# A change to a kernel

A Trainium2 kernel in raw Bass. Each change is traced through the code before it is run; then its result is given, and at the end why.

## The inputs

From the reference program:

~~~python
D_MODEL = 1024
BATCH = 1
SEQ = 512
DEPTH = 2
DEC_BATCH = 8
DEC_SEQ = 4
PAST_LEN = 4096
PAGE_SIZE = 128
N_A_LAYERS = DEPTH // 2
N_B_LAYERS = DEPTH - N_A_LAYERS
CONV_WIDTH = 31
D_FF = 4 * D_MODEL
N_HEADS = 8
QK_NOPE_DIM = 128
QK_ROPE_DIM = 64
V_HEAD_DIM = 128
Q_LORA = 768
KV_LORA = 256
ROPE_BASE = 10000.0
Q_BLOCK = 128
RMS_EPS = 1e-6
LN_EPS = 1e-5
ATTN_SCALE = (QK_NOPE_DIM + QK_ROPE_DIM) ** -0.5
kernel_name = 'yoco_conformer_conv_mla_decoder_step'
_drawn_inputs = setup_inputs
def setup_inputs(seed: int = 0) -> dict:
    key = jax.random.key(seed)
    ks = iter(jax.random.split(key, 40))
    f32 = jnp.float32
    n_pages = PAST_LEN // PAGE_SIZE
    n_used = DEC_BATCH * n_pages
    n_phys = (n_used * 5) // 4
    def nrm(shape, scale):
        return jax.random.normal(next(ks), shape, f32) * scale
    def gain(shape):
        return 1.0 + nrm(shape, 0.05)
    na, nbl = N_A_LAYERS, N_B_LAYERS
    d = D_MODEL
    page_table = jax.random.permutation(next(ks), n_phys)[:n_used].reshape(DEC_BATCH, n_pages).astype(jnp.int32)
    return {
        'x_prompt': nrm((BATCH, SEQ, d), 1.0),
        'x_sample': nrm((DEC_BATCH, DEC_SEQ, d), 1.0),
        'state_conv': nrm((na, DEC_BATCH, CONV_WIDTH - 1, d), 0.5),
        'cache_ckv': nrm((n_phys, PAGE_SIZE, KV_LORA), 1.0),
        'cache_kpe': nrm((n_phys, PAGE_SIZE, QK_ROPE_DIM), 1.0),
        'page_table': page_table,
        'g_mix': gain((DEPTH, d)),
        'g_ffn': gain((DEPTH, d)),
        'w_up': nrm((DEPTH, d, D_FF), d ** -0.5),
        'w_down': nrm((DEPTH, D_FF, d), 0.5 * D_FF ** -0.5),
        'w_pw1': nrm((na, d, 2 * d), d ** -0.5),
        'b_pw1': nrm((na, 2 * d), 0.02),
        'w_dw': nrm((na, CONV_WIDTH, d), CONV_WIDTH ** -0.5),
        'b_dw': nrm((na, d), 0.02),
        'g_cln': gain((na, d)),
        'b_cln': nrm((na, d), 0.02),
        'w_pw2': nrm((na, d, d), d ** -0.5),
        'b_pw2': nrm((na, d), 0.02),
        'g_kv_in': gain((d,)),
        'w_dkv': nrm((d, KV_LORA), d ** -0.5),
        'g_ckv': gain((KV_LORA,)),
        'w_kr': nrm((d, QK_ROPE_DIM), d ** -0.5),
        'w_uk': nrm((KV_LORA, N_HEADS, QK_NOPE_DIM), KV_LORA ** -0.5),
        'w_uv': nrm((KV_LORA, N_HEADS, V_HEAD_DIM), KV_LORA ** -0.5),
        'w_dq': nrm((nbl, d, Q_LORA), d ** -0.5),
        'g_q': gain((nbl, Q_LORA)),
        'w_uq': nrm((nbl, Q_LORA, N_HEADS * QK_NOPE_DIM), Q_LORA ** -0.5),
        'w_qr': nrm((nbl, Q_LORA, N_HEADS * QK_ROPE_DIM), Q_LORA ** -0.5),
        'w_o': nrm((nbl, N_HEADS * V_HEAD_DIM, d), (N_HEADS * V_HEAD_DIM) ** -0.5),
        'g_final': gain((d,)),
    }
def setup_inputs(seed=0):
    import zlib
    import numpy as np
    out = dict(_drawn_inputs(seed))
    spreads = {}
    factors = {'cache_ckv': 2.77,
     'cache_kpe': 5.254,
     'b_pw1': 2.716,
     'b_cln': 4.382,
     'b_pw2': 2.711,
     'g_q': 8.0}
    for name, (base, spread) in spreads.items():
        noise = np.random.default_rng([zlib.crc32(name.encode()), seed]).standard_normal(out[name].shape)
        drawn = base * np.exp(spread * noise) if base else spread * noise
        out[name] = __import__('jax').numpy.asarray(drawn.astype(out[name].dtype))
    for name, factor in factors.items():
        out[name] = (out[name] * factor).astype(out[name].dtype)
    return out
~~~

## The kernel

This version passes the check below. Parts that the changes do not touch are left out, as marked.

~~~python
from contextlib import ExitStack
import concourse.bass as bass
import numpy as np
from concourse import mybir
F32 = mybir.dt.float32
F32R = mybir.dt.float32r
I32 = mybir.dt.int32
ALU = mybir.AluOpType
ACT = mybir.ActivationFunctionType
AX = mybir.AxisListType
P = 128
D = 1024
DC = D // P
NP = 512
NB, NT = 8, 4
NS = NB * NT
T = NP + NS
HALF = T // 2
KH = DC // 2
# ... lines 20 to 26 left out
SB = 32
GROUPS = P // SB
# ... lines 29 to 36 left out
NH = 8
ROPE = 64
QL, KL = 768, 256
QC, KC = QL // P, KL // P
PAST, PAGE = 4096, 128
PAGES = PAST // PAGE
RPC = 8
# ... lines 44 to 58 stand in the diff
VEC, at = {}, 0
for name, n in (("g_mix0", DC), ("g_ffn0", DC), ("g_kv", DC), ("g_mix1", DC), ("g_ffn1", DC), ("g_final", DC),
                ("b_pw1", 2 * DC), ("b_dw", DC), ("g_cln", DC), ("b_cln", DC), ("b_pw2", DC), ("g_ckv", KC),
                ("g_q", QC), ("w_dw", DC * TAPS)):
    VEC[name] = at
    at += n
NVEC = at
CON, at = {}, 0
# ... lines 67 to 71 left out
    def __init__(self, eng, sem, lag=0, n=0):
        self.eng, self.sem, self.n = eng, sem, n - lag
# ... lines 74 to 80 left out
def plan():
# ... lines 82 to 113 left out
    def rotaries(n):
        units.append(Unit("qr", n, QC, block("qr", n, QC, P), 0))
        uq[0] = block("uq", 2 * n, QC, 2 * P)
# ... lines 117 to 135 left out
        x.after = None if held[x.place] is None else max(held[x.place:x.place + wide] + [units[u - 1].after or 0])
# ... lines 137 to 148 left out
def decoder_program(nc, xT, hist, vecs, diags, cons, rope_tab, rows0, page_table, cache_ckv, cache_kpe, w_pw1, w_pw2, w_up, w_down,
# ... lines 150 to 157 left out
    U_WO = at_u["wo", 0, 0]
# ... lines 159 to 165 left out
    with ExitStack() as ctx:
        def sb(name, shape, dt=F32, to=ctx):
            return to.enter_context(nc.sbuf_tensor(name, shape, dt))
        def sem(name):
            return ctx.enter_context(nc.semaphore(name))
        x = sb("x", [P, DC, T])
        shift_mem = ExitStack()
        shifted = sb("shifted", [P, SLOTS, GROUPS, SPAN], F32, shift_mem)
        shift_mem.close()
# ... lines 175 to 186 stand in the diff
        rows = sb("rows", [P, NB, CPS], I32)
        pt, r0 = sb("pt", [P, NB], I32), sb("r0", [P, CPS], I32)
        tap_mem = ExitStack()
        tap = sb("tap", [P, NB, NT, TAPS], F32, tap_mem)
        acc2 = sb("acc2", [P, T], F32, tap_mem)
        early_ones = sb("early_ones", [P, P], F32, tap_mem)
        tap_mem.close()
        wuv = sb("wuv", [P, KC, NH, P])
        ps = ctx.enter_context(nc.psum_tensor("ps", [P, 8, 512], F32))
# ... lines 196 to 233 left out
        smp_mem = ExitStack()
        nat0, kp0 = sb("nat0", [P, RPC * KL], F32, smp_mem), sb("kp0", [P, RPC * ROPE], F32, smp_mem)
        ss = sb("ss", [P, SK], F32, smp_mem)
        pts = sb("pts", [P, SETS, P], F32, smp_mem)
        pn = sb("pn", [NS, 2, P], F32, smp_mem)
        sn = sb("sn", [P, 2, NS], F32, smp_mem)
        fold_new = sb("fold_new", [P, SETS, NS], F32, smp_mem)
        fold_w = sb("fold_w", [P, 2, SPB, NS], F32, smp_mem)
        st, nmx = sb("st", [P, SETS, 2], F32, smp_mem), sb("nmx", [P, SETS], F32, smp_mem)
        stn, nmxn = sb("stn", [P, 2, 2], F32, smp_mem), sb("nmxn", [P, 2], F32, smp_mem)
        e_g = sb("e_g", [NS, SETS + 1, SPB, 2], F32, smp_mem)
        e_m, e_d = sb("e_m", [NS, 3], F32, smp_mem), sb("e_d", [NS, SETS + 1, SPB], F32, smp_mem)
        e_w, e_t = sb("e_w", [NS, SETS + 1, SPB], F32, smp_mem), sb("e_t", [NS, SETS + 1, SPB], F32, smp_mem)
# ... lines 247 to 257 stand in the diff
        last_mem = ExitStack()
        xh2, xl2 = sb("xh2", [P, DC, T], F32R, last_mem), sb("xl2", [P, DC, T], F32R, last_mem)
        yo = sb("yo", [P, DC, T], F32, last_mem)
        last_mem.close()
# ... lines 262 to 265 left out
        w_hi, w_lo = sem("w_hi"), sem("w_lo")
# ... lines 267 to 285 left out
        kcopy = sem("kcopy")
        vn_mm, k_hi, v_hi = sem("vn_mm"), sem("k_hi"), sem("v_hi")
        sc_mm, sc_max, pr_exp, pr_out = sem("sc_mm"), sem("sc_max"), sem("pr_exp"), sem("pr_out")
        pt_mm, pt_hi, pt_lo = sem("pt_mm"), sem("pt_hi"), sem("pt_lo")
# ... lines 290 to 296 stand in the diff
        n_mm, n_max, n_exp, n_pt, n_out = (sem(n) for n in ("n_mm", "n_max", "n_exp", "n_pt", "n_out"))
        zeros = sem("zeros")
        e_in, e_diff, e_exp, e_wn, e_fold, e_mm, e_out = (
            sem(n) for n in ("e_in", "e_diff", "e_exp", "e_wn", "e_fold", "e_mm", "e_out"))
# ... lines 301 to 304 left out
        ident = con[:, CON["ident"]:CON["ident"] + P]
# ... lines 306 to 308 left out
        ident32 = ident4[0:NS, :]
# ... lines 310 to 321 left out
            return sq[:, (SQUARES + i) % 2, PARTS[h]]
        def mask_prompt(i):
# ... lines 324 to 333 stand in the diff
        def bank_of(u):
            return 4 if u == 2 else 2 * (units[u].out % 2)
        def acc_of(u):
            return ps[:, bank_of(u):bank_of(u) + 2, 0:HALF]
        TA, TB = slice(0, HALF), slice(HALF, T)
# ... lines 339 to 342 left out
        wsum = wuv[:, :, :, :].rearrange("p c h m -> p (c h m)").rearrange("p (s k m) -> p s k m", s=4, k=KH)
        S1, S2, S3, S4 = range(4)
# ... lines 345 to 351 stand in the diff
        def pe_steps(c):
            return PE_TAPS // GROUPS if c < DC - 1 else STEPS
        def moved(c, s, g):
            n = NP + GROUPS * (pe_steps(c) - 1)
# ... lines 356 to 364 stand in the diff
        TGROUPS = [slice(0, 4 * P), slice(4 * P, 7 * P), slice(7 * P, 10 * P)]
        SBANK = [7, 6, 5, 4]
        RQ, RS, NSC_Q = rstd[:, 0:4], rstd[:, 4:4 + NS], rstd[:, 4 + NS:8 + NS]
        qns = acc[:, 0:NH * NS].rearrange("p (h s) -> p h s", s=NS)
        def weight(w, u):
            un = units[u]
            at = un.place * KH * P
# ... lines 372 to 395 left out
        def _(sp):
# ... lines 397 to 399 left out
            def load(n):
# ... lines 401 to 410 left out
                if name == "kr":
                    parts = [(j * ROPE, w_kr) for j in range(2)]
                elif name[:2] == "up":
                    parts = [(0, w_up[int(name[2])][:, i[0] * D + i[1] * P:i[0] * D + (i[1] + 2) * P])]
                elif name[:4] == "down":
                    parts = [(0, w_down[int(name[4])][i[0] * D:(i[0] + 1) * D, i[1] * P:(i[1] + 2) * P])]
                elif name == "dkv":
                    parts = [(0, w_dkv)]
                else:
                    w = dict(pw2=w_pw2, dq=w_dq, uq=w_uq, qr=w_qr, wo=w_o)[name]
                    parts = [(0, w[:, i * P:i * P + b["cols"]])]
# ... lines 422 to 434 left out
            def first_block(j):
                at = slice(units[j].col * DC, (units[j].col + P) * DC)
# ... lines 437 to 481 left out
        def _(pool):
            pf = nc.gpsimd
            def low(u):
                pool.wait_ge(w_hi, u + 1)
                pf.tensor_tensor(weight(wl, u), weight_raw(u), f32(weight(wh, u)), ALU.subtract).then_inc(w_lo, 1)
            def third_sum(layer, q):
# ... lines 488 to 492 left out
                pf.tensor_tensor(wsum[:, S3, :, :], a11, a21, ALU.subtract).then_inc(w_sum_pool, 1)
            def fourth_sum(layer, q):
                pool.wait_ge(w_sum_dve, 2 * (layer * PAIRS + q) + 2)
                a11, a12, a21, a22 = pair_raw(layer, q)
                pf.tensor_tensor(wsum[:, S4, :, :], a12, wsum[:, S2, :, :], ALU.subtract).then_inc(w_sum_pool, 1)
# ... lines 498 to 514 left out
            low(2)
            low(3)
# ... lines 517 to 524 stand in the diff
            pool.wait_ge(pool_at, CPS)
            for b in range(NB):
                pf.tensor_tensor(rows[:, b, :], rows[:, b, :], r0[:, :], ALU.add).then_inc(pool_at, 1)
# ... lines 528 to 531 left out
            for c in range(DC):
                pool.wait_ge(hi, DC + c + 1)
                pf.tensor_tensor(ml[:, c, :], v[:, c, :], f32(mh[:, c, :]), ALU.subtract).then_inc(lo, 1)
# ... lines 535 to 539 left out
            def gather(j):
                if j >= CB:
                    pool.wait_ge(ko_mm, 1 + (j - CB) // 2 + 1)
                at = rows[:, j // CPS, j % CPS:j % CPS + 1]
                pf.indirect_dma_start(latents(j), None, ck, bass.IndirectOffsetOnAxis(ap=at, axis=0)
                                      ).then_inc(c_in[j % CB], 16)
                pf.indirect_dma_start(rotaries(j), None, kk, bass.IndirectOffsetOnAxis(ap=at, axis=0)
                                      ).then_inc(c_in[j % CB], 16)
            for u in range(LD[0] + DC, U_WO):
                low(u)
                if u == UK[NH - 1]:
                    pool.wait_ge(pool_at, CPS + NB)
                    pool.wait_ge(mm, PROJ[NH - 1] + 1)
                    gather(0)
# ... lines 554 to 571 stand in the diff
        @block.scalar
        def _(act):
            af = nc.scalar
# ... lines 575 to 577 left out
            def load_roots():
                af.activation(eps[:, 2:3], eps[:, 0:1], ACT.Sqrt).then_inc(act_at, 1)
                own()
            def high(u):
# ... lines 582 to 595 left out
                af.activation(weight(wh, u), weight_raw(u), ACT.Copy).then_inc(w_hi, 1)
# ... lines 597 to 599 left out
            def split_hi(dst, a, scale=1.0):
                af.activation(dst, a, ACT.Copy, scale=scale).then_inc(hi, 1)
            nsq = [0]
            def square(a):
                lo_sq()
                af.activation(sq[:, nsq[0] % 2, :], a, ACT.Square).then_inc(sq_out, 1)
                nsq[0] += 1
            def root_of(dim, e=0, to=None):
                root_in()
                af.activation(halves(to or rstd[:, :]), SUMS, ACT.Sqrt, bias=eps[:, e:e + 1],
                              scale=1.0 / dim).then_inc(root, 1)
# ... lines 611 to 749 left out
            for part in (slice(0, 64), slice(64, P)):
                at = slice(0, 2) if part.start == 0 else slice(2, 4)
                split_hi(kr[part, at, :], kv[part, KC, 0:NP].unsqueeze(1).to_broadcast([64, 2, NP]))
            af.activation(k_new[:, :, :], kv[:, :, NP:T], ACT.Copy).then_inc(kcopy, 1)
# ... lines 754 to 759 left out
            def rotary_split(n):
                src_()
# ... lines 762 to 776 stand in the diff
                act.wait_ge(mm, PROJ[h] + 1)
                split_hi(halves(xh[:, QC + 1, :]), acc_of(PROJ[h]))
            def keys_high(h):
                ahead(UK[h])
                act.wait_ge(mm, UK[h] + 1)
                af.activation(knh[:, :], ps[:, 2 * (UK[h] % 2), :], ACT.Copy).then_inc(k_hi, 1)
            def values_high(n, a):
# ... lines 784 to 786 left out
                af.activation(vv[:, n % 2, 0, 2 * a:2 * a + 2, :].rearrange("p a b -> p (a b)"),
                              ps[:, 2 * (u % 2), :], ACT.Copy).then_inc(v_hi, 1)
            max_, pt_, pv_ = Seq(act, sc_max), Seq(act, pt_mm), Seq(act, pv_mm)
            def queries_s():
                act.wait_ge(qa_mm, 1)
# ... lines 792 to 803 stand in the diff
                    p = pr[:, POFF[i]:POFF[i] + P * (i + 1)]
                    af.activation(p, p, ACT.Exp, bias=stat[:, 0, i:i + 1], scale=-1.0,
                                  accum_out=stat[:, 1, i:i + 1]).then_inc(pr_exp, 1)
# ... lines 807 to 810 left out
            af.activation(v_new[:, :], ps[0:NS, 5, 0:KL], ACT.Copy).then_inc(kcopy, 1)
            root_in()
            af.activation(rstd[:, 0:4 + NS], ps[:, 6, 0:4 + NS], ACT.Sqrt, bias=eps[:, 0:1], scale=1.0 / QL).then_inc(root, 1)
# ... lines 814 to 818 left out
            for h in range(NH):
# ... lines 820 to 828 left out
                for g in range(3):
                    pt_()
                    af.activation(pth[:, TGROUPS[g]], ps[:, 4 + g, 0:TGROUPS[g].stop - TGROUPS[g].start], ACT.Copy).then_inc(pt_hi, 1)
                if h + 1 < NH:
                    if (h + 1) % 2 == 0:
                        rotary_split((h + 1) // 2)
                    keys_high(h + 1)
# ... lines 836 to 842 stand in the diff
                    rotary_samples((h + 1) // 2)
            def weights_out(b):
                act.wait_ge(e_diff, b + 1)
                af.activation(e_w[:, :, :], e_d[:, :, :], ACT.Exp, scale=SCALE).then_inc(e_exp, 1)
            def folded_out(b):
                act.wait_ge(e_mm, b + 1)
                af.activation(os_[:, :, :, NT * b:NT * b + NT].rearrange("p c h t -> p (c h) t"),
# ... lines 850 to 874 stand in the diff
            for c in range(DC):
                new_x(U_WO + c, xh2, "g_ffn1")
            mlp(1, "g_ffn1")
            for c in range(DC - 2):
# ... lines 879 to 882 left out
                af.activation(yo[:, c, :], x[:, c, :], ACT.Copy, scale=V("g_final", c)).then_inc(y_in, 1)
            def last_squared(i, h):
                act.wait_ge(last_in, 2 * h + i + 1)
                af.activation(last_square(i, h), x[:, DC - 2 + i, PARTS[h]], ACT.Square).then_inc(last_sq, 1)
            def last_scaled(i, h):
                c = DC - 2 + i
                af.activation(yo[:, c, PARTS[h]], x[:, c, PARTS[h]], ACT.Copy, scale=V("g_final", c)).then_inc(y_in, 1)
            def last_root(h):
                act.wait_ge(f_mm, 2 * h + 1)
                af.activation(t0[:, PART_ROOTS[h]], PART_SUMS[h], ACT.Sqrt, bias=eps[:, 0:1], scale=1.0 / D).then_inc(f_root, 1)
# ... lines 893 to 903 left out
        def _(dve):
# ... lines 905 to 907 left out
            def link(ins):
                ins.then_inc(dve_at, 1)
                own()
# ... lines 911 to 1092 left out
            def relu(dst, a, scale, sem_=None):
                ins = df.scalar_tensor_tensor(dst, a, 0.0, scale, ALU.max, ALU.mult)
# ... lines 1095 to 1204 left out
            for c in range(KC):
                df.scalar_tensor_tensor(kv[:, c, :], kv[:, c, :], V("g_ckv", c), rk[:, :], ALU.mult, ALU.mult).then_inc(src, 1)
# ... lines 1207 to 1220 left out
            def first_rotary():
                nrot[0] += 4
                dve.wait_ge(mm, QR[0] + 1)
                df.tensor_copy(halves(t0[:, :]), acc_of(QR[0])).then_inc(cos_out, 1)
# ... lines 1225 to 1227 left out
                df.tensor_tensor(t1[:, :], t1[:, :], sin, ALU.mult).then_inc(dve_at, 1)
                df.tensor_tensor(t0[:, :], t0[:, :], cos, ALU.mult).then_inc(dve_at, 1)
                own(2)
                df.tensor_tensor(t0[:, :], t0[:, :], t1[:, :], ALU.add).then_inc(src, 1)
                dve.wait_ge(src, FB * DC + 4)
            def query_scales():
                root_()
# ... lines 1235 to 1241 stand in the diff
                df.tensor_tensor(halves(t0[:, :]), acc_of(u), halves(cos), ALU.mult).then_inc(cos_out, 1)
                dve.wait_ge(rot, nrot[0])
                df.tensor_tensor(t1[:, :], t1[:, :], sin, ALU.mult).then_inc(freed, 1)
                dve.wait_ge(freed, units[u].done)
                dve.wait_ge(cos_out, n + 1)
                df.tensor_tensor(t0[:, :], t0[:, :], t1[:, :], ALU.add).then_inc(src, 1)
                dve.wait_ge(src, FB * DC + 4 + n)
            def rotary_split(n):
                hi_(2)
                nlo[0] += 2
                df.tensor_tensor(xh[64:P, QC, 0:NP], t0[0:64, 0:NP], f32(xh[0:64, QC, 0:NP]), ALU.subtract).then_inc(lo, 1)
                df.tensor_tensor(xl[0:64, QC, 0:NP], t0[64:P, 0:NP], f32(xl[64:P, QC, 0:NP]), ALU.subtract).then_inc(lo, 1)
            def rotary_samples(n):
                df.tensor_tensor(t0[:, NP:T], t0[:, NP:T], RS, ALU.mult).then_inc(rq_out, 1)
            def project(h):
# ... lines 1257 to 1259 left out
                df.tensor_tensor(qns[:, h, :], ps[:, 2 * (u % 2) + 1, HALF - NS:HALF], RS, ALU.mult).then_inc(freed, 1)
# ... lines 1261 to 1264 left out
            def values_low(n, a):
                vhi_()
# ... lines 1267 to 1278 stand in the diff
                for i in (3, 2, 1, 0):
                    sc_()
                    df.tensor_tensor_reduce(out=prob(i), in0=ps[:, SBANK[i], 0:P * (i + 1)], in1=mask_prompt(i), scale=NSC_Q[:, i:i + 1], scalar=BIG,
                                            op0=ALU.add, op1=ALU.min, accum_out=stat[:, 0, i:i + 1]).then_inc(sc_max, 1)
            def normed():
                exp_(4)
                link(df.reciprocal(stat[:, 2, :], stat[:, 1, :]))
                for i in (3, 2, 1, 0):
                    df.tensor_scalar(prob(i), prob(i), stat[:, 2, i:i + 1], None, ALU.mult).then_inc(pr_out, 1)
# ... lines 1288 to 1293 left out
            values_low(0, 1)
            rotary_samples(0)
# ... lines 1296 to 1301 stand in the diff
                    project(h + 1)
                for g in range(3):
# ... lines 1304 to 1306 left out
                if h + 1 < NH:
                    if (h + 1) % 2 == 0:
                        rotary_split((h + 1) // 2)
# ... lines 1310 to 1377 stand in the diff
                new_x(U_WO + c, xl2, xh2, "g_ffn1")
            mlp(1, FB * DC + 3 + NH // 2)
# ... lines 1380 to 1392 left out
            def outputs(h, cs):
                for c in cs:
                    df.tensor_tensor(yo[:, c, PARTS[h]], yo[:, c, PARTS[h]], PART_RSTD[h], ALU.mult).then_inc(y_out, 1)
# ... lines 1396 to 1409 left out
        def _(pe):
            tf = nc.tensor
# ... lines 1412 to 1522 left out
            for j in range(5):
                at = slice(0, P) if j < 4 else slice(P - NS, P)
# ... lines 1525 to 1606 left out
            def scores(h):
# ... lines 1608 to 1610 left out
                for i in (3, 2, 1, 0):
# ... lines 1612 to 1620 left out
                    tf.matmul(out, qr, kr[:, 2 - e, 0:n], start=False, stop=True).then_inc(sc_mm, 1)
            def turned(h):
                pe.wait_ge(pr_out, 4 * h + 4)
                for j in range(4):
                    for i in range(j, 4):
                        at = (3 * P if j == 3 else 0) + (i - j) * P
                        at = at - P if j == 3 else at
# ... lines 1628 to 1631 left out
            def outputs(h):
                pe.wait_ge(freed, units[UV[h // 2][1]].done)
                for j in range(4):
                    if j < 3:
                        pe.wait_ge(pt_lo, 3 * h + j + 1)
                    at = slice(TOFF[j], TOFF[j] + TW[j])
                    out = ps[:, 7, j * P:NP]
                    vh, vl = (vv[:, (h // 2) % 2, k, j, (h % 2) * P:(h % 2 + 1) * P] for k in range(2))
                    tf.matmul(out, vh, pth[:, at], start=(j == 0), stop=False)
                    tf.matmul(out, vh, ptl[:, at], start=False, stop=False)
                    m = tf.matmul(out, vl, pth[:, at], start=False, stop=(j == 3))
                m.then_inc(pv_mm, 1)
            def queries_s():
                pe.wait_ge(freed, units[PROJ[NH - 1]].done)
                for c in range(KC):
# ... lines 1647 to 1668 stand in the diff
            lo_(3)
            product(QR[0], xh, xl)
            for c in range(KC):
                m = tf.transpose(ps[0:NS, 5, c * P:(c + 1) * P], kv[:, c, NP:T], ident)
# ... lines 1673 to 1677 left out
            pe.wait_ge(kcopy, 2)
            for h in range(NH):
# ... lines 1680 to 1684 left out
                if h + 1 == NH:
                    queries_s()
                turned(h)
                if h + 1 < NH:
                    keys_product(h + 1)
# ... lines 1690 to 1707 stand in the diff
                        m = tf.matmul(ps[:, 4, n * NS:(n + 1) * NS], qs[:, c, SETS * n:SETS * (n + 1), :].rearrange("p a q -> p (a q)"),
                                      k_new[:, c, :], start=(c == 0), stop=(c == 2))
                m.then_inc(n_mm, 1)
# ... lines 1711 to 1725 stand in the diff
                    cols = slice(c * P, (c + 1) * P)
                    for k in range(SPB):
                        tf.matmul(out[:, c * NS:(c + 1) * NS], oc[:, (SPB * b + k) % SETS, cols], fold_w[:, b % 2, k, :],
                                  start=(k == 0), stop=False)
                    m = tf.matmul(out[:, c * NS:(c + 1) * NS], onew[:, b // SETS, cols], fold_new[:, b % SETS, :], start=False, stop=True)
                m.then_inc(e_mm, 1)
            def probs_turned(i):
                pe.wait_ge(ks_exp, i + 1)
# ... lines 1734 to 1740 stand in the diff
                pe.wait_ge(ko_out, i + 1)
# ... lines 1742 to 1748 stand in the diff
                begin(u)
                hw, lw = weight(wh, u), weight(wl, u)
                for k in ks:
                    for n, (w, a) in enumerate(((hw, mh), (hw, ml), (lw, mh))):
                        tf.matmul(ps[:, 2 * (u % 2), 0:HALF], w[:, k, :], a[:, k, 0:HALF],
                                  start=(k == 0 and n == 0), stop=(k == DC - 1 and n == 2))
            def out_second(u):
                hw, lw = weight(wh, u), weight(wl, u)
                for k in range(DC):
                    for n, (w, a) in enumerate(((hw, mh), (hw, ml), (lw, mh))):
# ... lines 1759 to 1789 stand in the diff
                for k in range(KC):
                    m = tf.matmul(ps[:, 5, h * NS:(h + 1) * NS], wuv[:, k, h, :], os_[:, k, h, :], start=(k == 0), stop=(k == KC - 1))
            m.then_inc(s_mm, 1)
            out_first(U_WO + 1, range(DC))
# ... lines 1794 to 1814 left out
            def broadcast(h):
                pe.wait_ge(f_recip, h + 1)
                for i, j in enumerate(PART_BLOCKS[h]):
                    at = slice(0, P) if j < 4 else slice(P - NS, P)
# ... lines 1819 to 1836 left out
def kernel(x_prompt, x_sample, state_conv, cache_ckv, cache_kpe, page_table, g_mix, g_ffn, w_up, w_down,
# ... lines 1838 to 1856 left out
    cons = np.concatenate([np.eye(P), np.ones((P, P)),
                           np.zeros((P, NP - P)), tri, new, np.tile(np.eye(SB), (P // SB, 1))], 1).astype(np.float32)
# ... lines 1859 to 1889 left out
~~~

## The check

Each version is built for the chip and then run in the instruction-level simulator with its race detector on. The run must end, and the outputs must be finite and agree with the reference within bounds. A version can fail by a data race, a semaphore race, a deadlock, NaN or inf, wrong values, a read of memory that it has not written, or a refusal by the build. The simulator fills memory that was never written with NaN and refuses most reads of bytes that still belong to an earlier tile.

## Change 1, to the kernel above

~~~diff
--- before.py
+++ after.py
@@ -44,15 +44,18 @@
 CK = P * RPC
 CPS = PAST // CK
 NCH = NB * CPS
-CB = 7
-ORDER = (0, 2, 1, 3, 4, 5, 7, 6, 8, 9)
+CB = 6
+KT = 3
+QB = (KL + ROPE) // 32
 SETS = 4
 SK = CK // 2
 NSC = NCH // 2
 SPB = CPS // 2
+FOLDS = SETS * SPB + 1
 SMP_GAP = (DC * T - RPC * KL - RPC * ROPE - SK - SETS * P - 2 * P - 2 * NS - SETS * NS - 2 * SPB * NS
            - 2 * SETS - SETS - 4 - 2 - 2 * (SETS + 1) * SPB - 3 - 4 * (SETS + 1) * SPB)
 SCALE = float((P + ROPE) ** -0.5)
+KT_GAP = (2 * DC * T + NH * KL) - (DC * T + 2 * RPC * (KL + ROPE) + SETS * KL)
 BIG, MASKED = 3.0e38, 1.0e35
 RMS_EPS, LN_EPS = 1e-6, 1e-5
 ROPE_BASE = 10000.0
@@ -175,12 +178,15 @@
         mh, ml = sb("mh", [P, DC, T], F32R), sb("ml", [P, DC, T], F32R)
         raw = sb("raw", [P, 2, DC * 2 * P])
         wh, wl = sb("wh", [P, 2, D], F32R), sb("wl", [P, 2, D], F32R)
+        turned_mem = ExitStack()
+        qrep = sb("qrep", [P, QB, NB, NS], F32, turned_mem)
+        turned_mem.close()
         t0, t1 = sb("t0", [P, T]), sb("t1", [P, T])
         sq = sb("sq", [P, 2, T])
         acc = sb("acc", [P, T])
         rstd = sb("rstd", [P, T])
         vec, con = sb("vec", [P, NVEC]), sb("con", [P, NCON])
-        qs = sb("qs", [P, KC + 2, NB, NS])
+        qs = sb("qs", [P, KC + 1, NB, NS])
         eps = sb("eps", [P, 3])
         v_new = sb("v_new", [NS, KL])
         k_new = sb("k_new", [P, 3, NS])
@@ -247,11 +253,12 @@
         wn = sb("wn", [NS, SETS + 1, SPB], F32, smp_mem)
         sb("gap", [P, SMP_GAP], F32, smp_mem)
         nat1, kp1 = sb("nat1", [P, RPC * KL], F32, smp_mem), sb("kp1", [P, RPC * ROPE], F32, smp_mem)
+        nat2, kp2 = sb("nat2", [P, RPC * KL], F32, smp_mem), sb("kp2", [P, RPC * ROPE], F32, smp_mem)
+        oc = sb("oc", [P, SETS, KL], F32, smp_mem)
+        sb("gap2", [P, KT_GAP], F32, smp_mem)
+        kt = sb("kt", [P, KT, RPC * (KL + ROPE)], F32, smp_mem)
         nat = sb("nat", [P, CB - 3, RPC * KL], F32, smp_mem)
         kp = sb("kp", [P, CB - 3, RPC * ROPE], F32, smp_mem)
-        kt = sb("kt", [P, 10, SK], F32, smp_mem)
-        nat6, kp6 = sb("nat6", [P, RPC * KL], F32, smp_mem), sb("kp6", [P, RPC * ROPE], F32, smp_mem)
-        oc = sb("oc", [P, SETS, KL], F32, smp_mem)
         onew = sb("onew", [P, 2, KL], F32, smp_mem)
         os_ = sb("os_", [P, KC, NH, NS], F32, smp_mem)
         smp_mem.close()
@@ -290,7 +297,7 @@
         pv_mm, pv_hi, pv_lo = sem("pv_mm"), sem("pv_hi"), sem("pv_lo")
         qa_mm = sem("qa_mm")
         c_in = [sem(f"c_in{i}") for i in range(CB)]
-        kt_mm, kt_act, kt_dve = sem("kt_mm"), sem("kt_act"), sem("kt_dve")
+        kt_out, q_mm, q_out = sem("kt_out"), sem("q_mm"), sem("q_out")
         ks_mm, ks_max, ks_exp = sem("ks_mm"), sem("ks_max"), sem("ks_exp")
         kp_mm, kp_out = sem("kp_mm"), sem("kp_out")
         ko_mm, ko_out = sem("ko_mm"), sem("ko_out")
@@ -324,10 +331,10 @@
             return con[:, CON["mask"] + 384 - P * i:CON["mask"] + 512]
         def latents(j):
             m = j % CB
-            return nat[:, m - 2, :] if 2 <= m < CB - 1 else (nat0, nat1, nat6)[min(m, 2)][:, :]
+            return nat[:, m - 3, :] if m >= 3 else (nat0, nat1, nat2)[m][:, :]
         def rotaries(j):
             m = j % CB
-            return kp[:, m - 2, :] if 2 <= m < CB - 1 else (kp0, kp1, kp6)[min(m, 2)][:, :]
+            return kp[:, m - 3, :] if m >= 3 else (kp0, kp1, kp2)[m][:, :]
         mask_new = con[:, CON["maskn"]:CON["maskn"] + 2 * NS].rearrange("p (a b) -> p a b", a=2)
         def halves(ap):
             return ap.rearrange("p (a b) -> p a b", a=2)
@@ -345,7 +352,7 @@
         T1, T2, T3, T4N = range(4)
         def f32(ap):
             return ap.bitcast(F32)
-        RING = (0, 1, 2, 7)
+        QBANK = (0, 1, 2, 3, 0)
         SUMS = ps[:, 6:8, 0:HALF]
         def conv_bank(c):
             return 4 + c % 2 if c < DC - 1 else 0
@@ -356,9 +363,17 @@
             return shifted[SB * s:SB * (s + 1), c % SLOTS, g, 0:n], ext[SB * g:SB * (g + 1), c, s:s + n]
         blocks5 = [slice(j * P, (j + 1) * P) for j in range(4)] + [slice(T - P, T)]
         RSTD = ps[:, 4:6, :].rearrange("p a b -> p (a b)")[:, 0:T]
-        def keys_at(n):
-            return ps[:, RING[n % 4], :]
-        FOLDED = ps[:, 3, 0:KC * NS]
+        def keys_turned(n):
+            slot = kt[:, n % KT, :]
+            return slot[:, 0:RPC * KL], slot[:, RPC * KL:RPC * (KL + ROPE)]
+        def keys_block(n, par, l):
+            nope, roped = keys_turned(n)
+            if l < KL // 32:
+                return nope.rearrange("p (q two l k) -> p q two l k", two=2, l=KL // 32, k=32)[:, :, par, l, :]
+            return roped.rearrange("p (q two l k) -> p q two l k", two=2, l=ROPE // 32, k=32)[:, :, par, l - KL // 32, :]
+        SCORES = ps[:, 4:8, 0:P]
+        FOLDED = ps[:, 0, 0:KC * NS]
+        PROBS, VALUES = ps[:, 1, :], ps[:, 3, :]
         POFF = [0, P, 3 * P, 6 * P]
         TOFF = [0, 4 * P, 7 * P, 9 * P]
         TW = [4 * P, 3 * P, 2 * P, P]
@@ -517,8 +532,6 @@
             pool.wait_ge(w_lo, 4)
             pf.memset(qs[64:128, KC, :, :], 0.0).then_inc(zeros, 1)
             pool.wait_ge(zeros, 1)
-            pf.memset(qs[0:64, KC + 1, :, :], 0.0).then_inc(zeros, 1)
-            pool.wait_ge(zeros, 2)
             pool.wait_ge(s_idx, 32)
             for k in range(CPS):
                 pf.tensor_scalar(rows[:, :, k], pt[:, :], float(PAGE // RPC), None, ALU.mult).then_inc(pool_at, 1)
@@ -554,18 +567,21 @@
                     gather(1)
             pool.wait_ge(qa_mm, 1)
             gather(2)
-            gather(3)
             pf.memset(fold_new[:, :, :], 0.0).then_inc(zeros, 1)
+            pool.wait_ge(zeros, 2)
+            pf.memset(e_g[:, SETS, :, 0], -BIG).then_inc(zeros, 1)
             pool.wait_ge(zeros, 3)
-            pf.memset(e_g[:, SETS, :, 0], -BIG).then_inc(zeros, 1)
+            pf.memset(e_g[:, SETS, :, 1], 0.0).then_inc(zeros, 1)
             pool.wait_ge(zeros, 4)
-            pf.memset(e_g[:, SETS, :, 1], 0.0).then_inc(zeros, 1)
-            pool.wait_ge(zeros, 5)
+            pool.wait_ge(pv_mm, NH)
+            for j in range(3, CB):
+                gather(j)
             low(U_WO)
             low(U_WO + 1)
-            pool.wait_ge(pv_mm, NH)
-            for j in range(4, NCH):
-                gather(j)
+            for i in range(NSC):
+                for j in (CB + 2 * i, CB + 2 * i + 1):
+                    if j < NCH:
+                        gather(j)
             for u in range(U_WO + 2, ML[1]):
                 low(u)
             mlp(1)
@@ -762,15 +778,10 @@
                 split_hi(xh[0:64, QC, 0:NP], t0[0:64, 0:NP])
                 split_hi(xl[64:P, QC, 0:NP], t0[64:P, 0:NP])
             def rotary_samples(n):
-                if n == 0:
-                    act.wait_ge(zeros, 2)
                 act.wait_ge(rq_out, n + 1)
                 for e in range(2):
-                    for half in range(2):
-                        af.activation(
-                            qs[64 * half:64 * half + 64, KC + half, :, NT * (2 * n + e):NT * (2 * n + e + 1)],
-                            t0[64 * e:64 * e + 64, NP:T].rearrange("p (b t) -> p b t", t=NT),
-                            ACT.Copy).then_inc(kcopy, 1)
+                    af.activation(qs[0:64, KC, :, NT * (2 * n + e):NT * (2 * n + e + 1)],
+                                  t0[64 * e:64 * e + 64, NP:T].rearrange("p (b t) -> p b t", t=NT), ACT.Copy).then_inc(kcopy, 1)
             def project(h):
                 if h > 0:
                     ahead(PROJ[h])
@@ -792,12 +803,9 @@
                 for c in range(KC):
                     af.activation(qs[:, c, :, :].rearrange("p b (h t) -> p h b t", t=NT),
                                   ps[:, 3, c * NH * NS:(c + 1) * NH * NS].rearrange("p (h b t) -> p h b t", h=NH, t=NT), ACT.Copy).then_inc(kcopy, 1)
-            def keys(i, groups):
-                if i >= NSC:
-                    return
-                for g in groups:
-                    act.wait_ge(kt_mm, 10 * i + g + 1)
-                    af.activation(kt[:, ORDER[g], :], keys_at(10 * i + g), ACT.Copy).then_inc(kt_act, 1)
+            def queries_out(m):
+                act.wait_ge(q_mm, m + 1)
+                af.activation(qrep[:, 2 * m:2 * m + 2, :, :].rearrange("p l b q -> p (l b q)"), ps[:, QBANK[m], :], ACT.Copy).then_inc(q_out, 1)
             def softmax():
                 for i in (3, 2, 1, 0):
                     max_()
@@ -836,7 +844,8 @@
                     if h // 2 + 1 < NH // 2:
                         values_high(h // 2 + 1, h % 2)
                 else:
-                    keys(0, (0, 2))
+                    for m in range(QB // 2):
+                        queries_out(m)
                 pv_()
                 af.activation(mh[:, h, 0:NP], ps[:, 7, :], ACT.Copy).then_inc(pv_hi, 1)
                 if h + 1 < NH and (h + 1) % 2 == 0:
@@ -850,25 +859,58 @@
                               FOLDED.rearrange("p (a t) -> p a t", t=NT), ACT.Copy).then_inc(e_out, 1)
             def probs_out(i):
                 act.wait_ge(kp_mm, i + 1)
-                af.activation(pts[:, :, :].rearrange("p a b -> p (a b)"), ps[:, 5, :], ACT.Copy).then_inc(kp_out, 1)
+                af.activation(pts[:, :, :].rearrange("p a b -> p (a b)"), PROBS, ACT.Copy).then_inc(kp_out, 1)
+            def values_out(i):
+                act.wait_ge(ko_mm, i + 2)
+                if i >= SETS:
+                    act.wait_ge(e_mm, (i - SETS) // SPB + 1)
+                af.activation(oc[:, i % SETS, :], VALUES[:, 0:KL], ACT.Copy).then_inc(ko_out, 1)
+            def collect(b):
+                act.wait_ge(ks_exp, SPB * (b + 1))
+                act.wait_ge(n_exp, 2)
+                act.wait_ge(zeros, 4)
+                if b > 0:
+                    act.wait_ge(e_wn, b)
+                at, g = SPB * (b % 2), NS * (b % SETS)
+                for s in range(SETS):
+                    af.activation(e_g[:, s, :, :], st[NS * s:NS * (s + 1), at:at + SPB, :], ACT.Copy).then_inc(e_in, 1)
+                af.activation(e_g[:, SETS, 0, :], stn[g:g + NS, b // SETS, :], ACT.Copy).then_inc(e_in, 1)
+            def folds(b):
+                act.wait_ge(e_wn, b + 1)
+                if b > 1:
+                    act.wait_ge(e_mm, b - 1)
+                for s in range(SETS):
+                    for k in range(SPB):
+                        af.activation(fold_w[NS * s:NS * (s + 1), b % 2, k, :], ident32, ACT.Copy, scale=wn[:, s, k:k + 1]).then_inc(e_fold, 1)
+                g = b % SETS
+                af.activation(fold_new[NS * g:NS * (g + 1), g, :], ident32, ACT.Copy, scale=wn[:, SETS, 0:1]).then_inc(e_fold, 1)
             act.wait_ge(n_max, 2)
             for n in range(2):
                 af.activation(sn[:, n, :], sn[:, n, :], ACT.Exp, bias=nmxn[:, n:n + 1], scale=SCALE,
                               accum_out=stn[:, n, 1:2]).then_inc(n_exp, 1)
-            keys(0, (4, 6))
             act.wait_ge(n_pt, 1)
-            af.activation(pn[:, :, :].rearrange("p a b -> p (a b)"), ps[0:NS, 5, 0:2 * P], ACT.Copy).then_inc(n_out, 1)
-            keys(0, (8,))
+            af.activation(pn[:, :, :].rearrange("p a b -> p (a b)"), PROBS[0:NS, 0:2 * P], ACT.Copy).then_inc(n_out, 1)
             for i in range(NSC):
+                if i > 0:
+                    values_out(i - 1)
+                if i > 0 and i % SPB == 0:
+                    weights_out(i // SPB - 1)
                 act.wait_ge(ks_max, i + 1)
-                af.activation(ss[:, :], ps[:, 3 + i % 2, :], ACT.Exp, bias=nmx[:, i % SETS:i % SETS + 1], scale=SCALE,
-                              accum_out=st[:, i % SETS, 1:2]).then_inc(ks_exp, 1)
+                af.activation(ss[:, :].rearrange("p (q g k) -> p g q k", q=SETS, g=GROUPS), SCORES.rearrange("p g (q k) -> p g q k", q=SETS), ACT.Exp,
+                              bias=nmx[:, i % SETS:i % SETS + 1], scale=SCALE, accum_out=st[:, i % SETS, 1:2]).then_inc(ks_exp, 1)
+                if i == 0:
+                    act.wait_ge(ko_mm, 1)
+                    af.activation(onew[:, :, :].rearrange("p a b -> p (a b)"), VALUES, ACT.Copy).then_inc(ko_out, 1)
+                probs_out(i)
+                if i % SPB == SPB - 1:
+                    collect(i // SPB)
+                elif i > 0:
+                    folds(i // SPB - 1)
                 if i > SPB and i % SPB == 1:
                     folded_out(i // SPB - 1)
-                keys(i + 1, (0, 2, 4, 6, 8))
-                probs_out(i)
-                if i % SPB == SPB - 1:
-                    weights_out(i // SPB)
+            weights_out(NB - 1)
+            folds(NB - 1)
+            values_out(NSC - 1)
             folded_out(NB - 1)
             act.wait_ge(s_mm, 1)
             af.activation(mh[:, :, NP:T], ps[:, 5, 0:NH * NS].rearrange("p (h s) -> p h s", s=NS), ACT.Copy).then_inc(s_hi, 1)
@@ -1235,7 +1277,7 @@
                 link(df.reciprocal(rstd[:, 0:4 + NS], rstd[:, 0:4 + NS]))
                 link(df.tensor_scalar(NSC_Q, RQ, -SCALE, None, ALU.mult))
             def rotary_turn(n):
-                dve.wait_ge(kcopy, 2 + 4 * n)
+                dve.wait_ge(kcopy, 2 + 2 * n)
                 u = QR[n]
                 nrot[0] += 4
                 dve.wait_ge(mm, u + 1)
@@ -1267,12 +1309,15 @@
                 high, low_ = (vv[:, n % 2, k, 2 * a:2 * a + 2, :].rearrange("p a b -> p (a b)") for k in range(2))
                 df.tensor_tensor(low_, ps[:, 2 * (UV[n][a] % 2), :], f32(high), ALU.subtract).then_inc(freed, 1)
             sc_, exp_, pth_, pvh_ = Seq(dve, sc_mm), Seq(dve, pr_exp), Seq(dve, pt_hi), Seq(dve, pv_hi)
-            def keys(i, groups):
-                if i >= NSC:
+            def turn_keys(n, parts=(0, 1)):
+                if n >= NCH:
                     return
-                for g in groups:
-                    dve.wait_ge(kt_mm, 10 * i + g + 1)
-                    df.tensor_copy(kt[:, ORDER[g], :], keys_at(10 * i + g)).then_inc(kt_dve, 1)
+                for k in parts:
+                    if k == 0:
+                        dve.wait_ge(c_in[n % CB], 32 * (n // CB + 1))
+                        if n >= KT:
+                            dve.wait_ge(ks_mm, (n - KT) // 2 + 1)
+                    df.transpose(keys_turned(n)[k], (latents(n), rotaries(n))[k]).then_inc(kt_out, 1)
             def prob(i):
                 return pr[:, POFF[i]:POFF[i] + P * (i + 1)]
             def softmax():
@@ -1296,6 +1341,8 @@
             for h in range(NH):
                 softmax()
                 normed()
+                if h + 1 == NH:
+                    turn_keys(0, (0,))
                 if h + 1 < NH:
                     if (h + 1) % 2 == 0:
                         rotary_turn((h + 1) // 2)
@@ -1310,68 +1357,41 @@
                     keys_low(h + 1)
                     if h // 2 + 1 < NH // 2:
                         values_low(h // 2 + 1, h % 2)
-                else:
-                    keys(0, (1,))
                 pvh_()
                 df.tensor_tensor(ml[:, h, 0:NP], ps[:, 7, :], f32(mh[:, h, 0:NP]), ALU.subtract).then_inc(pv_lo, 1)
                 if h + 1 < NH and (h + 1) % 2 == 0:
                     rotary_samples((h + 1) // 2)
-            def collect(b):
-                dve.wait_ge(ks_exp, SPB * (b + 1))
-                dve.wait_ge(n_exp, 2)
-                dve.wait_ge(zeros, 5)
-                at, g = SPB * (b % 2), NS * (b % SETS)
-                for s in range(SETS):
-                    df.tensor_copy(e_g[:, s, :, :], st[NS * s:NS * (s + 1), at:at + SPB, :]).then_inc(e_in, 1)
-                df.tensor_copy(e_g[:, SETS, 0, :], stn[g:g + NS, b // SETS, :]).then_inc(e_in, 1)
-            def folds(b):
-                dve.wait_ge(e_wn, b + 1)
-                if b > 1:
-                    dve.wait_ge(e_mm, b - 1)
-                for s in range(SETS):
-                    df.tensor_tensor(fold_w[NS * s:NS * (s + 1), b % 2, :, :], ident32.unsqueeze(1).to_broadcast([NS, SPB, NS]),
-                                     wn[:, s, :].unsqueeze(2).to_broadcast([NS, SPB, NS]), ALU.mult).then_inc(e_fold, 1)
-                g = b % SETS
-                df.tensor_scalar(fold_new[NS * g:NS * (g + 1), g, :], ident32, wn[:, SETS, 0:1], None, ALU.mult).then_inc(e_fold, 1)
-            def weights(b):
+            def weights_first(b):
                 dve.wait_ge(e_in, (SETS + 1) * (b + 1))
                 link(df.tensor_reduce(e_m[:, 0:1], e_g[:, :, :, 0], AX.XY, ALU.max))
                 df.tensor_scalar(e_d[:, :, :], e_g[:, :, :, 0], e_m[:, 0:1], None, ALU.subtract).then_inc(e_diff, 1)
+            def weights_second(b):
                 dve.wait_ge(e_exp, b + 1)
                 link(df.tensor_tensor(e_t[:, :, :], e_w[:, :, :], e_g[:, :, :, 1], ALU.mult))
                 link(df.tensor_reduce(e_m[:, 1:2], e_t[:, :, :], AX.XY, ALU.add))
                 link(df.reciprocal(e_m[:, 2:3], e_m[:, 1:2]))
                 if b > 0:
-                    dve.wait_ge(e_fold, (SETS + 1) * b)
+                    dve.wait_ge(e_fold, FOLDS * b)
                 df.tensor_scalar(wn[:, :, :], e_w[:, :, :], e_m[:, 2:3], None, ALU.mult).then_inc(e_wn, 1)
-            def values_out(i):
-                dve.wait_ge(ko_mm, i + 2)
-                if i >= SETS:
-                    dve.wait_ge(e_mm, (i - SETS) // SPB + 1)
-                df.tensor_copy(oc[:, i % SETS, :], ps[:, 6, 0:KL]).then_inc(ko_out, 1)
             dve.wait_ge(n_mm, 1)
             link(df.tensor_tensor(sn[:, :, :], ps[:, 4, 0:2 * NS].rearrange("p (a b) -> p a b", a=2), mask_new, ALU.min))
             link(df.tensor_reduce(stn[:, :, 0], sn[:, :, :], AX.X, ALU.max))
             df.tensor_scalar(nmxn[:, :], stn[:, :, 0], -SCALE, None, ALU.mult).then_inc(n_max, 2)
-            keys(0, (3, 5, 7, 9))
+            turn_keys(0, (1,))
+            turn_keys(1)
             for i in range(NSC):
+                turn_keys(2 * i + 2)
+                if i > 0 and i % SPB == 0:
+                    weights_first(i // SPB - 1)
                 dve.wait_ge(ks_mm, i + 1)
                 m = st[:, i % SETS, 0:1]
-                link(df.tensor_reduce(m, ps[:, 3 + i % 2, :], AX.X, ALU.max))
+                link(df.tensor_reduce(m, SCORES, AX.XY, ALU.max))
                 df.tensor_scalar(nmx[:, i % SETS:i % SETS + 1], m, -SCALE, None, ALU.mult).then_inc(ks_max, 1)
-                if i == 0:
-                    dve.wait_ge(ko_mm, 1)
-                    df.tensor_copy(onew[:, :, :].rearrange("p a b -> p (a b)"), ps[:, 6, :]).then_inc(ko_out, 1)
-                keys(i + 1, (1, 3, 5, 7, 9))
-                if i > 0:
-                    values_out(i - 1)
-                if i % SPB == SPB - 1:
-                    collect(i // SPB)
-                    weights(i // SPB)
-                elif i > 0:
-                    folds(i // SPB - 1)
-            folds(NB - 1)
-            values_out(NSC - 1)
+                if i > 0 and i % SPB == 0:
+                    weights_second(i // SPB - 1)
+                turn_keys(2 * i + 3)
+            weights_first(NB - 1)
+            weights_second(NB - 1)
             dve.wait_ge(s_hi, 1)
             df.tensor_tensor(ml[:, :, NP:T], ps[:, 5, 0:NH * NS].rearrange("p (h s) -> p h s", s=NS), f32(mh[:, :, NP:T]), ALU.subtract).then_inc(s_lo, 1)
             for c in range(DC):
@@ -1647,22 +1667,15 @@
                     for h in range(NH):
                         m = tf.matmul(ps[:, 3, (c * NH + h) * NS:(c * NH + h + 1) * NS], wukT[:, h, c * P:(c + 1) * P], qns[:, h, :], start=True, stop=True)
                 m.then_inc(qa_mm, 1)
-            def keys(i, groups):
-                if i >= NSC:
-                    return
-                for o in groups:
-                    g = ORDER[o]
-                    j, k = 2 * i + g // 5, g % 5
-                    if k == 0:
-                        pe.wait_ge(c_in[j % CB], 32 * (j // CB + 1))
-                    n = 10 * i + o
-                    if n >= 4:
-                        pe.wait_ge((kt_act, kt_dve)[n % 2], (n - 4) // 2 + 1)
-                    for q in range(4):
-                        a = (rotaries(j)[:, 2 * q * ROPE:2 * (q + 1) * ROPE] if k == 4 else
-                             latents(j)[:, (2 * q + k // 2) * KL + (k % 2) * P:(2 * q + k // 2) * KL + (k % 2 + 1) * P])
-                        m = tf.transpose(keys_at(n)[:, q * P:(q + 1) * P], a, ident)
-                    m.then_inc(kt_mm, 1)
+            def queries_turned(m):
+                if m == QB // 2 - 1:
+                    pe.wait_ge(q_out, 1)
+                for e in range(2):
+                    l = 2 * m + e
+                    for g in range(GROUPS):
+                        o = tf.matmul(ps[32 * g:32 * g + 32, QBANK[m], e * NB * NS:(e + 1) * NB * NS], ident[:, 32 * (l % 4):32 * (l % 4) + 32],
+                                      qs[:, l // 4, :, :].rearrange("p b q -> p (b q)"), start=True, stop=True)
+                o.then_inc(q_mm, 1)
             lo_(7)
             keys_product(0)
             values_product(0, 0)
@@ -1690,18 +1703,25 @@
                     if h // 2 + 1 < NH // 2:
                         values_product(h // 2 + 1, h % 2)
                 else:
-                    keys(0, range(3))
+                    pe.wait_ge(kcopy, 2 + 2 * NH // 2 + KC)
+                    for m in range(QB // 2):
+                        queries_turned(m)
                 outputs(h)
-            def scores_s(i, c):
+            def scores_s(i):
                 b = i // SPB
-                pe.wait_ge(kt_act, 5 * i + (4, 5, 5)[c])
-                pe.wait_ge(kt_dve, 5 * i + (3, 4, 5)[c])
-                for s in range(SETS):
-                    q = qs[:, c if c < KC else KC + s % 2, b, :]
-                    k = kt[:, 5 * (s // 2) + (2 * (s % 2) + c if c < KC else 4), :]
-                    m = tf.matmul(ps[NS * s:NS * (s + 1), 3 + i % 2, :], q, k, start=(c == 0), stop=(c == 2))
-                if c == 2:
-                    m.then_inc(ks_mm, 1)
+                pe.wait_ge(kt_out, 4 * i + 4)
+                if i == 0:
+                    pe.wait_ge(q_out, QB // 2)
+                    pe.wait_ge(n_max, 2)
+                else:
+                    pe.wait_ge(ks_exp, i)
+                for l in range(QB):
+                    for s in range(SETS):
+                        for g in range(GROUPS):
+                            rows_ = slice(32 * g, 32 * g + 32)
+                            m = tf.matmul(ps[NS * s:NS * (s + 1), 4 + g, 0:P], qrep[rows_, l, b, :], keys_block(2 * i + s // 2, s % 2, l)[rows_],
+                                          start=(l == 0), stop=(l == QB - 1))
+                m.then_inc(ks_mm, 1)
             def scores_new():
                 for n in range(2):
                     for c in range(3):
@@ -1711,15 +1731,15 @@
             def probs_new():
                 pe.wait_ge(n_exp, 2)
                 for n in range(2):
-                    m = tf.transpose(ps[0:NS, 5, n * P:(n + 1) * P], sn[:, n, :], ident)
+                    m = tf.transpose(PROBS[0:NS, n * P:(n + 1) * P], sn[:, n, :], ident)
                 m.then_inc(n_pt, 1)
             def values_new():
                 pe.wait_ge(n_out, 1)
                 for n in range(2):
-                    m = tf.matmul(ps[:, 6, n * KL:(n + 1) * KL], pn[:, n, :], v_new[:, :], start=True, stop=True)
+                    m = tf.matmul(VALUES[:, n * KL:(n + 1) * KL], pn[:, n, :], v_new[:, :], start=True, stop=True)
                 m.then_inc(ko_mm, 1)
             def folded(b):
-                pe.wait_ge(e_fold, (SETS + 1) * (b + 1))
+                pe.wait_ge(e_fold, FOLDS * (b + 1))
                 pe.wait_ge(ko_out, 1 + SPB * (b + 1))
                 out = FOLDED
                 for c in range(KC):
@@ -1734,7 +1754,7 @@
                 if i == 0:
                     pe.wait_ge(n_out, 1)
                 for q in range(SETS):
-                    m = tf.transpose(ps[:, 5, q * P:(q + 1) * P], ss[:, q * P:(q + 1) * P], ident)
+                    m = tf.transpose(PROBS[:, q * P:(q + 1) * P], ss[:, q * P:(q + 1) * P], ident)
                 m.then_inc(kp_mm, 1)
             def values(i):
                 pe.wait_ge(kp_out, i + 1)
@@ -1742,7 +1762,7 @@
                 for q in range(SETS):
                     for s in range(SETS):
                         r = 2 * q + s % 2
-                        m = tf.matmul(ps[NS * s:NS * (s + 1), 6, 0:KL], pts[:, q, NS * s:NS * (s + 1)],
+                        m = tf.matmul(VALUES[NS * s:NS * (s + 1), 0:KL], pts[:, q, NS * s:NS * (s + 1)],
                                       latents(2 * i + s // 2)[:, r * KL:(r + 1) * KL], start=(q == 0), stop=(q == SETS - 1))
                 m.then_inc(ko_mm, 1)
             def out_first(u, ks):
@@ -1759,31 +1779,26 @@
                         m = tf.matmul(ps[:, 2 * (u % 2) + 1, 0:HALF], w[:, k, :], a[:, k, HALF:T],
                                       start=(k == 0 and n == 0), stop=(k == DC - 1 and n == 2))
                 m.then_inc(mm, 1)
-            pe.wait_ge(kcopy, 2 + 4 * NH // 2 + KC)
             scores_new()
             pe.wait_ge(pv_lo, NH)
-            keys(0, range(3, 8))
             probs_new()
-            keys(0, range(8, 10))
             for i in range(NSC):
-                if i > SPB and i % SPB == 0:
-                    pe.wait_ge(e_out, i // SPB - 1)
-                for c in range(3):
-                    scores_s(i, c)
-                if i > 0:
-                    values(i - 1)
-                else:
+                scores_s(i)
+                if i == 0:
                     values_new()
                 if i > SPB and i % SPB == 1:
+                    if i // SPB > 1:
+                        pe.wait_ge(e_out, i // SPB - 1)
                     folded(i // SPB - 1)
-                keys(i + 1, range(9))
+                if i == NSC - 1:
+                    out_first(U_WO, range(3))
                 probs_turned(i)
-                keys(i + 1, (9,))
-            out_first(U_WO, range(3))
-            values(NSC - 1)
-            out_first(U_WO, range(3, 6))
+                if i == NSC - 1:
+                    out_first(U_WO, range(3, 5))
+                values(i)
+            out_first(U_WO, range(5, DC))
+            pe.wait_ge(e_out, NB - 1)
             folded(NB - 1)
-            out_first(U_WO, range(6, DC))
             pe.wait_ge(e_out, NB)
             pe.wait_ge(kp_out, NSC)
             for h in range(NH):
~~~

### Trace

1. The hunks in order.
 - Constants: CB 7→6, KT=3, QB=10, FOLDS=9, KT_GAP; ORDER goes.
 - `qrep` [P,10,8,32] laid over what follows `wl`; `qs` loses one plane.
 - Sample memory re-laid: nat1, nat2, oc, gap2, kt [P,3,2560], nat/kp with 3 slots.
 - Semaphores `kt_out`, `q_mm`, `q_out` replace three `kt_*`.
 - `latents`/`rotaries` index; QBANK; SCORES banks 4–7, FOLDED 0, PROBS 1, VALUES 3.
 - Pool: one memset fewer (`zeros` ends at 4), gathers regrouped.
 - ACT: `rotary_samples` has 2 copies; `queries_out`, `values_out`, `collect`, `folds` arrive.
 - DVE: `turn_keys`, split `weights`.
 - PE: `queries_turned`, tiled `scores_s`, reordered loop and tail.

2. Space. DC*T = 4352 floats. KT_GAP = (8704+2048) − (4352+5120+1024) = 256, positive. The part after the first 4352 was 2560+8192+2048+5120+2560+1024+1024 = 22528 floats; now 5120+1024+256+7680+7680+1024 = 22784. That is +256 floats, or 1024 bytes. `qs` gave back 8*32 = 256 floats. The sum is unchanged if both sit on one stack, as their order suggests.

3. Is the DVE transpose the right layout? The Trainium skill (VectorE) says that DVE transposes 32×32 blocks independently. Block (g, column block) of a chunk becomes: partition 32g+d holds feature d, column k holds row 32g+k. The column index is r*256+l*32+d, and `(q two l k)` with r = 2q+par picks block l; the rope part is r*64+l*32+d. The contraction needs query features 32l..32l+31 on each partition group. `queries_turned` gives `ident[:, 32*(l%4)...]` times `qs[:, l//4]`: l=0 plane 0, l=7 plane 1 rows 96–127, l=9 plane 2 rows 32–63. Correct.

4. SCORES sums. Each (s,g) targets quadrant s of bank 4+g, `start=(l == 0)`. The skill (PSUM) has `first_mm` clear one bank × quadrant, so the 16 interleaved groups do not meet. Row tile g always has its own bank, so different row tiles never share a bank. But is the score left spread over groups? No: each group holds other key rows. The Exp writes `ss` as (q g k), index 128q+32g+k, so `probs_turned` puts row 32g+k on its partition, matching `latents` with r = 2q+s%2.

5. Who cleared `qs[64:128, KC]` before PE reads it? The ACT wait on `zeros` is gone. Pool still waits `zeros, 1` and afterwards issues all later `low(u)`, whose `w_lo` the products need. ACT writes only partitions 0–63. This closes without the removed wait. `k_new` is multiplied by zeros there as before.

6. `kcopy`: 2 + 4*2 + 2 = 12, and PE waits `2 + 2 * NH // 2 + KC` = 12. DVE waits 2+2n for n=1..3: 4, 6, 8, each reached after n `rotary_samples`. Does ACT reach `queries_s` before `queries_out`? Its call is in left-out lines, but it is not in the printed lines after the `else`, and `queries_out` replaced `keys(0,...)` at the same place, which follows the softmax copies. No cycle shows.

7. `qrep` overlay: 2560 floats over t0 (0–543), t1 (–1087), sq (–2175), acc (–2559, its first 384 floats). `qns` is acc 0–255, last read by the qa_mm matmuls. ACT writes after q_mm, which follows kcopy 12, so qa_mm and the t0 copies are complete; t1 and t0 were last used by DVE before `rq_out` 4. Later users come after s_hi, with scores_s(15) done. `rstd` starts at 2720, untouched.

8. QBANK: m=0..3 write banks 0–3, m=4 writes bank 0 after q_out 1. Bank 3 held the qa result, read before kcopy 12. Banks 0–2 held projections and keys of the last heads, consumed before scores(7). PROBS on bank 1 is written by probs_new after `n_exp` 2; ACT is a strict FIFO by the skill, so queries_out(1) is finished. VALUES is written after `q_out` 5.

9. `kt` ring. Chunk n is complete at kt_out 2n+2; scores_s(i) waits 4i+4. Reuse: n=3 needs ks_mm 1, n=4 (slot 1, chunk 1) needs 1, n=5 (slot 2, chunk 2) needs 2, n=6 (slot 0, chunk 3) needs 2, n=31 needs 15. Each matches the last reader. turn(2i+2) needs ks_mm i, already met; turn(2i+3) needs i+1, just met.

10. Gather ring. j=6,7 wait ko_mm 2 = values(0); j=31 waits 14. Does this cover the DVE read of that slot? values(0) follows scores_s(0), which waited kt_out 4, so yes. In DVE trip i both turns need values(i−2), already possible. No cycle.

11. First writes over prompt buffers. nat2/kp2 lie at offsets of about 6912–9471, inside the range gathers 2 and 3 wrote at the same qa_mm. `kt` slot 0's first 2048 floats lie at about 10752–12799, written in head 7 after scores(7). The buffers beneath are in left-out lines; the size equals `kr` (4*512), last read by scores(7), but this cannot be closed. The rest of `kt` waits for n_mm, after outputs(7) on PE.

12. ACT loop. Trip 0: Exp, ko_mm 1, onew, probs_out(0). Trip 1: values_out(0) at ko_mm 2, collect(0). Trip 2: weights_out(0) needs e_diff 1 from DVE before its ks_mm 3; folds(0) needs e_wn 1, which follows ks_max 3. Trip 3: collect(1), folded_out(0); PE folded(0) needs e_fold 9 = 4*2+1 and ko_out 3 (onew and two values). Trip 5: values_out(4) needs e_mm 1, given in PE trip 3. All met. Tail: weights_first(7) has e_in 40, folds(7) e_mm 6, values_out(15) ko_mm 17, folded(7) ko_out 17.

13. Hazards. `pts` rewritten in trip i after ko_mm i+1: values(i−1) done. PROBS rewritten after kp_out i. VALUES rewritten after `ko_out, i + 1`. SCORES rewritten after ks_exp i, which follows ks_max. `st` slot 0 at i=4 follows weights_first(1), e_in 10. `e_g` waits e_wn b; `wn` waits e_fold 9b. `collect` waits zeros 4, which is the final count.

14. Tail banks. `out_first(U_WO)` uses bank 2*(U_WO%2), and its result stays unread across folded(7) in bank 0. Is U_WO even? The plan is left out. The new map leaves exactly bank 2 free, which suits an odd U_WO; an even one would lose that result. Then `out_first(U_WO + 1)` in bank 0 follows e_out 8.

15. Operand rules. Copy with a per-partition scale is already used for `yo`. The Exp has three free dims, like the `qs` copy. The matmul's moving operand is [32,4,32] against a 2-D output of 128; the counts agree.

16. Weighed: no count, ring or bank fails in the printed lines. The riskiest access is head 7's `kt` write over a prompt buffer, ordered behind scores(7) by `sc_()`; second is bank 0 in the tail, resting on the parity of U_WO. The forecast is a pass.

Verdict before the run: it passes the check (chance of passing: 77 in 100).

### Result

The version passed the check. It also gave the right result on a Trainium2 chip.

## Why change 1 passed

A near version failed with a data race:

~~~text
RaceCondition: Serialization hazard (Pool instruction with Q7 core 2 writing SBUF partitions 32-47 then Pool instruction with Q7 core 0 writing SBUF partitions 32-47): the earlier instruction is Pool instruction #275 and engine Pool is only synchronized with Pool instructions through #267 when the current instruction issues; two Q7 cores both reading, or both writing, the same 16 SBUF partitions at the same time can corrupt data and hang the Pool engine (seen on trn2 hardware). Make the Pool engine wait for the earlier instruction's completion before it issues the current one.
Earlier instruction:
[cut]
~~~

From that version to this one:

~~~diff
--- before.py
+++ after.py
@@ -52,4 +52,5 @@
 NSC = NCH // 2
 SPB = CPS // 2
+FOLDS = SETS * SPB + 1
 SMP_GAP = (DC * T - RPC * KL - RPC * ROPE - SK - SETS * P - 2 * P - 2 * NS - SETS * NS - 2 * SPB * NS
            - 2 * SETS - SETS - 4 - 2 - 2 * (SETS + 1) * SPB - 3 - 4 * (SETS + 1) * SPB)
@@ -565,13 +566,4 @@
                     gather(0)
                     gather(1)
-            def folds(b):
-                pool.wait_ge(e_wn, b + 1)
-                if b > 1:
-                    pool.wait_ge(e_mm, b - 1)
-                for s in range(SETS):
-                    pf.tensor_tensor(fold_w[NS * s:NS * (s + 1), b % 2, :, :], ident32.unsqueeze(1).to_broadcast([NS, SPB, NS]),
-                                     wn[:, s, :].unsqueeze(2).to_broadcast([NS, SPB, NS]), ALU.mult).then_inc(e_fold, 1)
-                g = b % SETS
-                pf.tensor_scalar(fold_new[NS * g:NS * (g + 1), g, :], ident32, wn[:, SETS, 0:1], None, ALU.mult).then_inc(e_fold, 1)
             pool.wait_ge(qa_mm, 1)
             gather(2)
@@ -591,6 +583,4 @@
                     if j < NCH:
                         gather(j)
-                if i % SPB == SPB - 1:
-                    folds(i // SPB)
             for u in range(U_WO + 2, ML[1]):
                 low(u)
@@ -886,4 +876,13 @@
                     af.activation(e_g[:, s, :, :], st[NS * s:NS * (s + 1), at:at + SPB, :], ACT.Copy).then_inc(e_in, 1)
                 af.activation(e_g[:, SETS, 0, :], stn[g:g + NS, b // SETS, :], ACT.Copy).then_inc(e_in, 1)
+            def folds(b):
+                act.wait_ge(e_wn, b + 1)
+                if b > 1:
+                    act.wait_ge(e_mm, b - 1)
+                for s in range(SETS):
+                    for k in range(SPB):
+                        af.activation(fold_w[NS * s:NS * (s + 1), b % 2, k, :], ident32, ACT.Copy, scale=wn[:, s, k:k + 1]).then_inc(e_fold, 1)
+                g = b % SETS
+                af.activation(fold_new[NS * g:NS * (g + 1), g, :], ident32, ACT.Copy, scale=wn[:, SETS, 0:1]).then_inc(e_fold, 1)
             act.wait_ge(n_max, 2)
             for n in range(2):
@@ -906,7 +905,10 @@
                 if i % SPB == SPB - 1:
                     collect(i // SPB)
+                elif i > 0:
+                    folds(i // SPB - 1)
                 if i > SPB and i % SPB == 1:
                     folded_out(i // SPB - 1)
             weights_out(NB - 1)
+            folds(NB - 1)
             values_out(NSC - 1)
             folded_out(NB - 1)
@@ -1370,5 +1372,5 @@
                 link(df.reciprocal(e_m[:, 2:3], e_m[:, 1:2]))
                 if b > 0:
-                    dve.wait_ge(e_fold, (SETS + 1) * b)
+                    dve.wait_ge(e_fold, FOLDS * b)
                 df.tensor_scalar(wn[:, :, :], e_w[:, :, :], e_m[:, 2:3], None, ALU.mult).then_inc(e_wn, 1)
             dve.wait_ge(n_mm, 1)
@@ -1738,5 +1740,5 @@
                 m.then_inc(ko_mm, 1)
             def folded(b):
-                pe.wait_ge(e_fold, (SETS + 1) * (b + 1))
+                pe.wait_ge(e_fold, FOLDS * (b + 1))
                 pe.wait_ge(ko_out, 1 + SPB * (b + 1))
                 out = FOLDED
~~~

The easiest place to break was the engine that runs `folds(b)`. The near version ran it on Pool: `fold_w[NS * s:NS * (s + 1), b % 2, :, :]` with s=1 starts at partition 32, so Pool core 0 writes 32–47. A full-width Pool instruction starting at partition 0 has core 2 write those same partitions. The message gives exactly this pair of cores and shows Pool synchronized only through #267 when #275 was the earlier instruction. The earlier one is likely a full-width `low(U_WO)` or `low(U_WO + 1)`, since no printed line makes Pool wait for the completion of either before the first fold; the message as cut does not name it.

The rule comes from the message: Pool must wait for the earlier completion before another core writes those 16 partitions. At the first fold the wait on `e_wn` does not cover either `low`, and the wait on `e_mm` is not made yet (`if b > 1`).

In this version `af.activation(fold_w[...], ident32, ACT.Copy, scale=wn[:, s, k:k + 1])` does the work on ScalarE, so the shifted-start Pool writes are gone. The remaining printed one, `qs[64:128, KC, :, :]`, stands between `pool.wait_ge(w_lo, 4)` and `pool.wait_ge(zeros, 1)`. One ACT call per s and k, and one more for `fold_new`, give 4*2+1 = 9 increments, and `FOLDS` carries 9 into both the DVE and PE waits.

The trace in hindsight. The forecast was right. Steps 9, 10, 12 and 13 decided it, with the `kt`, gather, `e_fold` and bank reuse counts; recounted, they hold. Step 12 has the 9 increments of `folds`, but no step compares the start partitions of neighbouring Pool instructions, the hazard the near version met. Step 5 closes the `qs` memset only for its PE reader. Steps 6, 11 and 14 rested on left-out lines: the place of `queries_s`, the buffer beneath `kt` slot 0, and the parity of `U_WO`. The pass, in the simulator and on the chip, leaves no failure from any of these in the runs made; the parity itself is still not printed.

To carry over. When small per-quadrant writes are placed on or taken off Pool, compare each instruction's start partition with that of the Pool instructions before it not yet waited for, and recount the semaphore if the number of calls changes.
